# Re-partitioning of the PSUM accumulators in the MLP stage, with matching rewrites of the evacuation, the last LN2 transposes and the final LayerNorm

A Trainium2 kernel in Tile, reviewed for correctness before it was run.

## The reference

~~~python
import math
import jax, jax.numpy as jnp
from jax import lax
import numpy as np
D_MODEL = 1024
BATCH = 1
SEQ = 1024
DEPTH = 1
MEM_LEN = 256
D_MIX = D_MODEL
SSD_WIDTH = D_MIX // 2
SSD_HEAD_DIM = 64
SSD_HEADS = SSD_WIDTH // SSD_HEAD_DIM
SSD_GROUPS = 2
SSD_HEADS_PER_GROUP = SSD_HEADS // SSD_GROUPS
SSD_STATE = 128
SSD_CONV = 4
SSD_CHUNK = 128
SSD_XBC = SSD_WIDTH + 2 * SSD_GROUPS * SSD_STATE
S5_WIDTH = D_MIX // 4
S5_GROUP_CH = 16
S5_GROUPS = S5_WIDTH // S5_GROUP_CH
S5_STATE = 64
RG_WIDTH = D_MIX - SSD_WIDTH - S5_WIDTH
RG_BLOCKS = 4
RG_BLOCK_DIM = RG_WIDTH // RG_BLOCKS
RG_CONV = 4
RG_C = 8.0
XA_HEADS = 4
XA_HEAD_DIM = D_MODEL // XA_HEADS
D_FF = 4 * D_MODEL
ALPHA = (2.0 * DEPTH) ** 0.25
BETA = (8.0 * DEPTH) ** -0.25
LN_EPS = 1e-5
IN_COLS = (SSD_WIDTH, SSD_XBC, SSD_HEADS, S5_WIDTH, RG_WIDTH, RG_WIDTH)
D_IN = SSD_WIDTH + SSD_XBC + SSD_HEADS + S5_WIDTH + RG_WIDTH + RG_WIDTH
kernel_name = "hybrid_ssd_s5_rglru_deepnorm"
def layer_norm(x, g, b):
    x32 = x.astype(jnp.float32)
    mu = jnp.mean(x32, axis=-1, keepdims=True)
    var = jnp.mean(jnp.square(x32 - mu), axis=-1, keepdims=True)
    return (x32 - mu) * lax.rsqrt(var + LN_EPS) * g.astype(jnp.float32) + b.astype(jnp.float32)
def causal_dwconv(x, w, b):
    k, c = w.shape
    y = lax.conv_general_dilated(x, w[:, None, :].astype(x.dtype), window_strides=(1,),
                                 padding=[(k - 1, 0)], dimension_numbers=('NWC', 'WIO', 'NWC'),
                                 feature_group_count=c)
    return y + b.astype(x.dtype)
def _lin_combine(left, right):
    a1, b1 = left
    a2, b2 = right
    return a1 * a2, a2 * b1 + b2
def linear_scan(a, b):
    return lax.associative_scan(_lin_combine, (a, b), axis=1)[1]
def ssd_mixer(z, xbc, dt_raw, conv_w, conv_b, dt_bias, a_log, d_skip, norm_w):
    bsz, seq, _ = z.shape
    nc = seq // SSD_CHUNK
    xbc = jax.nn.silu(causal_dwconv(xbc, conv_w.astype(jnp.float32), conv_b.astype(jnp.float32)))
    xs = xbc[..., :SSD_WIDTH]
    bm = xbc[..., SSD_WIDTH:SSD_WIDTH + SSD_GROUPS * SSD_STATE]
    cm = xbc[..., SSD_WIDTH + SSD_GROUPS * SSD_STATE:]
    dt = jax.nn.softplus(dt_raw + dt_bias.astype(jnp.float32))
    a = -jnp.exp(a_log.astype(jnp.float32))
    g, hg, p, n, q = SSD_GROUPS, SSD_HEADS_PER_GROUP, SSD_HEAD_DIM, SSD_STATE, SSD_CHUNK
    xh = xs.reshape(bsz, seq, SSD_HEADS, p)
    xdt = (xh * dt[..., None]).reshape(bsz, nc, q, g, hg, p)
    adt = (dt * a).reshape(bsz, nc, q, g, hg).transpose(0, 1, 3, 4, 2)
    bc = bm.reshape(bsz, nc, q, g, n)
    cc = cm.reshape(bsz, nc, q, g, n)
    a_cs = jnp.cumsum(adt, axis=-1)
    mask = jnp.tril(jnp.ones((q, q), dtype=bool))
    seg = a_cs[..., :, None] - a_cs[..., None, :]
    lmat = jnp.exp(jnp.where(mask, seg, -jnp.inf))
    cb = jnp.einsum('bclgn,bcsgn->bcgls', cc, bc)
    y_diag = jnp.einsum('bcgls,bcghls,bcsghp->bclghp', cb, lmat, xdt)
    decay_states = jnp.exp(a_cs[..., -1:] - a_cs)
    states = jnp.einsum('bclgn,bcghl,bclghp->bcghpn', bc, decay_states, xdt)
    chunk_decay = jnp.exp(a_cs[..., -1])
    def step(s, inp):
        st, dec = inp
        return s * dec[..., None, None] + st, s
    init = jnp.zeros((bsz, g, hg, p, n), jnp.float32)
    _, prev = lax.scan(step, init, (jnp.moveaxis(states, 1, 0), jnp.moveaxis(chunk_decay, 1, 0)))
    prev = jnp.moveaxis(prev, 0, 1)
    y_off = jnp.einsum('bclgn,bcghpn,bcghl->bclghp', cc, prev, jnp.exp(a_cs))
    y = (y_diag + y_off).reshape(bsz, seq, SSD_HEADS, p) + xh * d_skip.astype(jnp.float32)[:, None]
    y = y.reshape(bsz, seq, SSD_WIDTH) * jax.nn.silu(z)
    y = y * lax.rsqrt(jnp.mean(jnp.square(y), axis=-1, keepdims=True) + LN_EPS)
    return y * norm_w.astype(jnp.float32)
def s5_mixer(u, lam_re, lam_im, log_step, b_re, b_im, c_re, c_im, d_skip, glu_w, glu_b):
    bsz, seq, _ = u.shape
    f32 = jnp.float32
    ug = u.reshape(bsz, seq, S5_GROUPS, S5_GROUP_CH).astype(jnp.complex64)
    lam = lax.complex(lam_re.astype(f32), lam_im.astype(f32))
    step = jnp.exp(log_step.astype(f32))[:, None]
    lam_bar = jnp.exp(lam * step)
    bmat = lax.complex(b_re.astype(f32), b_im.astype(f32))
    b_bar = ((lam_bar - 1.0) / lam)[..., None] * bmat
    bu = jnp.einsum('gpc,blgc->blgp', b_bar, ug)
    h = linear_scan(jnp.broadcast_to(lam_bar, bu.shape), bu)
    cmat = lax.complex(c_re.astype(f32), c_im.astype(f32))
    y = jnp.real(jnp.einsum('gcp,blgp->blgc', cmat, h)).reshape(bsz, seq, S5_WIDTH)
    y = jax.nn.gelu(y + d_skip.astype(f32) * u)
    return y * jax.nn.sigmoid(jnp.einsum('blc,ce->ble', y, glu_w.astype(f32)) + glu_b.astype(f32))
def rglru_mixer(xr, gate_in, conv_w, conv_b, wa, ba, wx, bx, lam):
    bsz, seq, _ = xr.shape
    f32 = jnp.float32
    xc = causal_dwconv(xr, conv_w.astype(f32), conv_b.astype(f32))
    xh = xc.reshape(bsz, seq, RG_BLOCKS, RG_BLOCK_DIM)
    r = jax.nn.sigmoid(jnp.einsum('blhi,hij->blhj', xh, wa.astype(f32)) + ba.astype(f32)).reshape(bsz, seq, RG_WIDTH)
    i = jax.nn.sigmoid(jnp.einsum('blhi,hij->blhj', xh, wx.astype(f32)) + bx.astype(f32)).reshape(bsz, seq, RG_WIDTH)
    log_a = -RG_C * r * jax.nn.softplus(-lam.astype(f32))
    a = jnp.exp(log_a)
    mult = jnp.sqrt(-jnp.expm1(2.0 * log_a))
    h = linear_scan(a, mult * (i * xc))
    return h * jax.nn.gelu(gate_in)
def cross_attention(x, mem, wq, wk, wv, wo):
    bsz, seq, _ = x.shape
    f32 = jnp.float32
    q = jnp.einsum('bld,de->ble', x, wq.astype(f32)).reshape(bsz, seq, XA_HEADS, XA_HEAD_DIM)
    k = jnp.einsum('bmd,de->bme', mem, wk.astype(f32)).reshape(bsz, -1, XA_HEADS, XA_HEAD_DIM)
    v = jnp.einsum('bmd,de->bme', mem, wv.astype(f32)).reshape(bsz, -1, XA_HEADS, XA_HEAD_DIM)
    s = jnp.einsum('blhd,bmhd->bhlm', q, k) * (1.0 / math.sqrt(XA_HEAD_DIM))
    pr = jax.nn.softmax(s, axis=-1)
    o = jnp.einsum('bhlm,bmhd->blhd', pr, v).reshape(bsz, seq, D_MODEL)
    return jnp.einsum('ble,ed->bld', o, wo.astype(f32))
def squared_relu_mlp(x, w1, w2):
    hdn = jnp.square(jax.nn.relu(jnp.einsum('bld,df->blf', x, w1.astype(jnp.float32))))
    return jnp.einsum('blf,fd->bld', hdn, w2.astype(jnp.float32))
def setup_inputs(seed: int = 0) -> dict:
    key = jax.random.key(seed)
    ks = iter(jax.random.split(key, 64))
    f32 = jnp.float32
    def nrm(shape, scale):
        return jax.random.normal(next(ks), shape, f32) * scale
    def uni(shape, lo, hi):
        return jax.random.uniform(next(ks), shape, f32, lo, hi)
    L = DEPTH
    x = nrm((BATCH, SEQ, D_MODEL), 1.0)
    mem = nrm((BATCH, MEM_LEN, D_MODEL), 1.0)
    dt0 = jnp.exp(uni((L, SSD_HEADS), math.log(1e-3), math.log(1e-1)))
    a_rg = uni((L, RG_WIDTH), 0.9, 0.999) ** (1.0 / RG_C)
    n_idx = jnp.arange(S5_STATE, dtype=f32)
    return {
        "x": x,
        "mem": mem,
        "w_in": nrm((L, D_MODEL, D_IN), D_MODEL ** -0.5),
        "w_out": nrm((L, D_MIX, D_MODEL), BETA * D_MIX ** -0.5),
        "ssd_conv_w": nrm((L, SSD_CONV, SSD_XBC), SSD_CONV ** -0.5),
        "ssd_conv_b": nrm((L, SSD_XBC), 0.02),
        "ssd_dt_bias": dt0 + jnp.log(-jnp.expm1(-dt0)),
        "ssd_a_log": jnp.log(uni((L, SSD_HEADS), 1.0, 16.0)),
        "ssd_d": 1.0 + nrm((L, SSD_HEADS), 0.02),
        "ssd_norm_w": 1.0 + nrm((L, SSD_WIDTH), 0.02),
        "s5_lam_re": -0.5 + nrm((L, S5_GROUPS, S5_STATE), 0.01),
        "s5_lam_im": jnp.pi * n_idx + nrm((L, S5_GROUPS, S5_STATE), 0.01),
        "s5_log_step": uni((L, S5_GROUPS), math.log(1e-3), math.log(1e-1)),
        "s5_b_re": nrm((L, S5_GROUPS, S5_STATE, S5_GROUP_CH), (2.0 * S5_GROUP_CH) ** -0.5),
        "s5_b_im": nrm((L, S5_GROUPS, S5_STATE, S5_GROUP_CH), (2.0 * S5_GROUP_CH) ** -0.5),
        "s5_c_re": nrm((L, S5_GROUPS, S5_GROUP_CH, S5_STATE), (2.0 * S5_STATE) ** -0.5),
        "s5_c_im": nrm((L, S5_GROUPS, S5_GROUP_CH, S5_STATE), (2.0 * S5_STATE) ** -0.5),
        "s5_d": nrm((L, S5_WIDTH), 1.0),
        "s5_glu_w": nrm((L, S5_WIDTH, S5_WIDTH), S5_WIDTH ** -0.5),
        "s5_glu_b": nrm((L, S5_WIDTH), 0.02),
        "rg_conv_w": nrm((L, RG_CONV, RG_WIDTH), RG_CONV ** -0.5),
        "rg_conv_b": nrm((L, RG_WIDTH), 0.02),
        "rg_wa": nrm((L, RG_BLOCKS, RG_BLOCK_DIM, RG_BLOCK_DIM), RG_BLOCK_DIM ** -0.5),
        "rg_ba": nrm((L, RG_BLOCKS, RG_BLOCK_DIM), 0.02),
        "rg_wx": nrm((L, RG_BLOCKS, RG_BLOCK_DIM, RG_BLOCK_DIM), RG_BLOCK_DIM ** -0.5),
        "rg_bx": nrm((L, RG_BLOCKS, RG_BLOCK_DIM), 0.02),
        "rg_lambda": jnp.log(a_rg / (1.0 - a_rg)),
        "ln1_g": 1.0 + nrm((L, D_MODEL), 0.02),
        "ln1_b": nrm((L, D_MODEL), 0.02),
        "xa_wq": nrm((L, D_MODEL, D_MODEL), D_MODEL ** -0.5),
        "xa_wk": nrm((L, D_MODEL, D_MODEL), D_MODEL ** -0.5),
        "xa_wv": nrm((L, D_MODEL, D_MODEL), BETA * D_MODEL ** -0.5),
        "xa_wo": nrm((L, D_MODEL, D_MODEL), BETA * D_MODEL ** -0.5),
        "ln2_g": 1.0 + nrm((L, D_MODEL), 0.02),
        "ln2_b": nrm((L, D_MODEL), 0.02),
        "mlp_w1": nrm((L, D_MODEL, D_FF), BETA * D_MODEL ** -0.5),
        "mlp_w2": nrm((L, D_FF, D_MODEL), BETA * D_FF ** -0.5),
        "ln3_g": 1.0 + nrm((L, D_MODEL), 0.02),
        "ln3_b": nrm((L, D_MODEL), 0.02),
    }
def reference(x, mem, w_in, w_out, ssd_conv_w, ssd_conv_b, ssd_dt_bias, ssd_a_log, ssd_d, ssd_norm_w,
              s5_lam_re, s5_lam_im, s5_log_step, s5_b_re, s5_b_im, s5_c_re, s5_c_im, s5_d, s5_glu_w, s5_glu_b,
              rg_conv_w, rg_conv_b, rg_wa, rg_ba, rg_wx, rg_bx, rg_lambda, ln1_g, ln1_b,
              xa_wq, xa_wk, xa_wv, xa_wo, ln2_g, ln2_b, mlp_w1, mlp_w2, ln3_g, ln3_b):
    f32 = jnp.float32
    out_dtype = x.dtype
    h = x.astype(f32)
    memf = mem.astype(f32)
    split_idx = []
    acc = 0
    for w in IN_COLS[:-1]:
        acc += w
        split_idx.append(acc)
    for l in range(DEPTH):
        proj = jnp.einsum('bld,dk->blk', h, w_in[l].astype(f32))
        z, xbc, dt_raw, u_s5, x_rg, g_rg = jnp.split(proj, split_idx, axis=-1)
        y_ssd = ssd_mixer(z, xbc, dt_raw, ssd_conv_w[l], ssd_conv_b[l], ssd_dt_bias[l], ssd_a_log[l],
                          ssd_d[l], ssd_norm_w[l])
        y_s5 = s5_mixer(u_s5, s5_lam_re[l], s5_lam_im[l], s5_log_step[l], s5_b_re[l], s5_b_im[l],
                        s5_c_re[l], s5_c_im[l], s5_d[l], s5_glu_w[l], s5_glu_b[l])
        y_rg = rglru_mixer(x_rg, g_rg, rg_conv_w[l], rg_conv_b[l], rg_wa[l], rg_ba[l], rg_wx[l], rg_bx[l],
                           rg_lambda[l])
        y = jnp.concatenate([y_ssd, y_s5, y_rg], axis=-1)
        y = jnp.einsum('ble,ed->bld', y, w_out[l].astype(f32))
        h = layer_norm(ALPHA * h + y, ln1_g[l], ln1_b[l])
        h = layer_norm(ALPHA * h + cross_attention(h, memf, xa_wq[l], xa_wk[l], xa_wv[l], xa_wo[l]),
                       ln2_g[l], ln2_b[l])
        h = layer_norm(ALPHA * h + squared_relu_mlp(h, mlp_w1[l], mlp_w2[l]), ln3_g[l], ln3_b[l])
    return h.astype(out_dtype)
_first_inputs = setup_inputs
def setup_inputs(seed=0):
    import zlib
    import numpy as np
    out = dict(_first_inputs(seed))
    spreads = {}
    factors = {'ssd_conv_b': 5.171,
     'ssd_d': 8.0,
     'ssd_norm_w': 23.274,
     's5_lam_re': 64.0,
     's5_lam_im': 64.0,
     's5_log_step': 64.0,
     's5_b_re': 64.0,
     's5_b_im': 64.0,
     's5_c_re': 64.0,
     's5_c_im': 64.0,
     's5_glu_b': 200.0,
     'rg_conv_b': 94.76,
     'rg_ba': 200.0,
     'rg_bx': 200.0,
     'ln1_g': 25.983,
     'ln1_b': 22.987,
     'ln2_g': 7.718,
     'ln2_b': 7.781,
     'ln3_g': 20.343,
     'ln3_b': 21.427,
     's5_glu_w': 43.507,
     'rg_wa': 38.392,
     'rg_wx': 21.848,
     'rg_lambda': 32.32,
     's5_d': 4.242,
     'rg_conv_w': 8.0}
    for name, (base, spread) in spreads.items():
        noise = np.random.default_rng([zlib.crc32(name.encode()), seed]).standard_normal(out[name].shape)
        drawn = base * np.exp(spread * noise) if base else spread * noise
        out[name] = __import__('jax').numpy.asarray(drawn.astype(out[name].dtype))
    for name, factor in factors.items():
        out[name] = (out[name] * factor).astype(out[name].dtype)
    return out
_narrow_inputs = setup_inputs
def setup_inputs(seed=0):
    out = dict(_narrow_inputs(seed))
    wider = {'mem': 5.27,
     's5_glu_b': 9.67,
     'ln1_g': 3.14,
     'ln1_b': 3.15,
     'xa_wq': 5.26,
     'xa_wk': 5.26,
     'xa_wv': 5.23,
     'xa_wo': 5.26,
     'ln3_g': 3.07,
     'ln3_b': 3.07}
    for name, times in wider.items():
        mean = out[name].mean()
        out[name] = (mean + times * (out[name] - mean)).astype(out[name].dtype)
    return out
_drawn_inputs = setup_inputs
def setup_inputs(seed=0):
    import zlib
    import numpy as np
    out = dict(_drawn_inputs(seed))
    spreads = {}
    factors = {}
    for name, (base, spread) in spreads.items():
        noise = np.random.default_rng([zlib.crc32(name.encode()), seed]).standard_normal(out[name].shape)
        drawn = base * np.exp(spread * noise) if base else spread * noise
        out[name] = __import__('jax').numpy.asarray(drawn.astype(out[name].dtype))
    for name, factor in factors.items():
        out[name] = (out[name] * factor).astype(out[name].dtype)
    return out
~~~

## The kernel before

This version passed the check below.

Parts that the change does not touch are left out, as marked.

~~~python
import math
from contextlib import ExitStack
import numpy as np
import concourse.bass as bass
import concourse.tile as tile
from concourse import mybir
from concourse._compat import with_exitstack
F32 = mybir.dt.float32
F32R = mybir.dt.float32r
I32 = mybir.dt.int32
AF = mybir.ActivationFunctionType
ALU = mybir.AluOpType
AX = mybir.AxisListType
PSUM = bass.MemoryType.PSUM
DRAM = bass.MemoryType.DRAM
T = 1024
D = 1024
KD = 8
NM = 256
NH = 4
FF = 4096
ALPHA = 2.0 ** 0.25
EPS = 1e-5
WG = 260
RING = 5240
RAWS = 25 * 64
PK = {}
# ... lines 28 to 33 left out
NPK = _o
RW = {}
# ... lines 36 to 39 left out
RWS = 24
@with_exitstack
def kernel_body(ctx: ExitStack, tc: tile.TileContext, xT: bass.AP, x: bass.AP, memT: bass.AP,
# ... lines 43 to 47 left out
    V, S, G, PE = nc.vector, nc.scalar, nc.gpsimd, nc.tensor
    def pool(stack, name, side, bufs=1, **kw):
        return stack.enter_context(tc.tile_pool(name=name, bufs=bufs, side=side, reuse_waits="tile", **kw))
# ... lines 51 to 65 left out
    def split(hi, lo, src, e=None):
        ins = S.copy(out=hi, in_=src)
        sub(lo, src, hi.bitcast(F32), e)
        return ins.ins
    def mm3(ps, l, r, first, last):
        PE.matmul(ps, lhsT=l[0], rhs=r[0], start=first, stop=False)
        PE.matmul(ps, lhsT=l[0], rhs=r[1], start=False, stop=False)
        PE.matmul(ps, lhsT=l[1], rhs=r[0], start=False, stop=last)
    class Weaver:
# ... lines 75 to 81 left out
        def run(self, fill, n=None, stop=None):
            for dur in fill:
# ... lines 84 to 94 left out
                if stop is not None and not self.has(stop):
                    return
        def finish(self, *tasks):
            for e in list(self.live):
                if not tasks or any(e[0] is t for t in tasks):
# ... lines 100 to 109 left out
    dram = ctx.enter_context(tc.tile_pool(name="scratch", bufs=1, space=DRAM))
    ringst = ExitStack()
    ringp = pool(ringst, "ring", "right")
    raws_ = ringp.tile([128, RAWS], F32, name="raws")[:, 0:6 * WG].rearrange("p (n k c) -> p n k c", n=3, k=2)
    ring = ringp.tile([128, RING], F32R, name="ring")[:, 0:20 * WG]
    ident = const.tile([128, 128], F32, name="ident")
    tri = const.tile([128, 128], F32, name="tri")
    ones = const.tile([128, 128], F32, name="ones")
# ... lines 118 to 147 left out
    AHEAD = 3
    const.tile([128, 16], F32, name="pad")
    A = pool(ctx, "A", "left").tile([128, 2, 2, KD, 512], F32R, name="A")
# ... lines 151 to 156 left out
    nwc = const.tile([128, 4], F32, name="nwc")
    nhalf = const.tile([128, 1], F32, name="nhalf")
# ... lines 159 to 163 left out
    zs = [zp.tile([128, 512], F32, name=f"zs{c}") for c in range(8)]
    yf = [zp.tile([128, T], F32, name=f"yf{i}") for i in range(4)]
    mps = ExitStack()
    psm = mps.enter_context(tc.tile_pool(name="psm", bufs=5, space=PSUM, reuse_waits="tile"))
    psa = mps.enter_context(tc.tile_pool(name="psa", bufs=3, space=PSUM, reuse_waits="tile"))
    def bank(p=None, nm="ps"):
        return (p or psm).tile([128, 512], F32, tag="ps", name=nm)
    mixc = ExitStack()
    mc = pool(mixc, "mixc", "right")
    pks = mc.tile([128, NPK], F32, name="pks")
    rws = mc.tile([128, RWS], F32, name="rws")
# ... lines 175 to 180 left out
    dt = mc.tile([128, 64], F32, name="dt")
    acs = mc.tile([128, 64], F32, name="acs")
    eacs = mc.tile([128, 64], F32, name="eacs")
    dec = mc.tile([128, 64], F32, name="dec")
    etot = mc.tile([128, 64], F32, name="etot")
    sp4 = mc.tile([128, 2], F32, name="sp4")
    def load_x(t, parts=1, i=0):
        xr = yf[t % 4].rearrange("p (k t) -> p k t", k=8)
        n = 8 // parts
# ... lines 190 to 239 left out
    def log1p_exp_neg(o, e, pl, n):
        w = pl.tile([128, n], F32, name="l1w")
        w2_ = pl.tile([128, n], F32, name="l1w2")
        p = pl.tile([128, n], F32, name="l1p")
# ... lines 244 to 252 left out
    def softplus(o, xin, pl, n, neg=False):
        ab = pl.tile([128, n], F32, name="spab")
        mx = pl.tile([128, n], F32, name="spmx")
# ... lines 256 to 262 left out
    BT = sd1.tile([128, 2, T], F32, name="BT")
    CT = sd1.tile([128, 2, T], F32, name="CT")
    s5st = ExitStack()
    s5 = pool(s5st, "s5", "right")
    def small(n, w=8, dty=F32):
        return s5.tile([128, w], dty, name=n)
# ... lines 269 to 271 left out
    Lr = s5.tile([128, 8, 9], F32, name="Lr")
    Li = s5.tile([128, 8, 9], F32, name="Li")
    Br = s5.tile([128, 8, 16], F32, name="Br")
    Bi = s5.tile([128, 8, 16], F32, name="Bi")
    r8 = small("r8")
    MAGIC = 12582912.0
    def w4(shape=(128, 2, 4, 128)):
        return s5.tile(list(shape), F32, tag="w4", name="w4", bufs=4)
    def tm_(w=512):
        return s5.tile([128, 576], F32, tag="tm", name="tm", bufs=2)[:, 0:w]
    def ms_():
        return s5.tile([128, 128], F32, tag="ms", name="ms", bufs=3)
# ... lines 284 to 317 left out
    def s5_params():
# ... lines 319 to 355 left out
        lt1 = s5.tile([128, 8, 4], F32, name="lt1")
        lt2 = s5.tile([128, 8, 4], F32, name="lt2")
# ... lines 358 to 406 left out
    def s5_bt(bs):
        BTq = []
        for ri in range(2):
            BT_ = s5.tile([128, 4, 128], F32, name=f"BT{ri}")
# ... lines 411 to 416 left out
    def s5_ph(q):
        a = slice(4 * q, 4 * q + 4)
        PHr, PHi = (s5.tile([128, 4, 128], F32, name=n) for n in ("PHr", "PHi"))
# ... lines 420 to 430 left out
    def s5_x(q):
        a = slice(4 * q, 4 * q + 4)
        sh = [128, 4, 9, 16]
        XR, XI = (s5.tile(sh, F32, name=n) for n in ("XR", "XI"))
# ... lines 435 to 445 left out
    scr_m = dram.tile([2, 128, 128], F32, name="scr_m")
    def s5_m(q, XR, XI):
        D = [ms_().rearrange("p (a g i) -> p a g i", a=4, g=2) for _ in range(2)]
# ... lines 449 to 465 left out
    def s5_mt(q, ms):
        MM = s5.tile([128, 8, 128], F32, name="MM")
# ... lines 468 to 478 left out
    scr_u = dram.tile([256, 8, 128], F32, name="scr_u")
# ... lines 480 to 484 left out
    def s5_load(q):
        U = w4((128, 8, 128))
# ... lines 487 to 524 left out
    scr_y = dram.tile([256, 8, 128], F32, name="scr_y")
# ... lines 526 to 544 left out
    def s5_first():
# ... lines 546 to 550 left out
        X = s5h["X", 0] = s5_x(0)
# ... lines 552 to 556 left out
    def s5_core():
        while ("MM", 0) not in s5h or "u" not in s5h:
            yield
        U = s5_load(0)
# ... lines 561 to 567 left out
        X = s5_x(1)
        PH = s5_ph(1)
# ... lines 570 to 574 left out
        MM = s5_mt(1, ms)
# ... lines 576 to 593 left out
    def wide():
        return rg.tile([128, T], F32, tag="wide", name="wide", bufs=5)
# ... lines 596 to 648 left out
    scr_a = dram.tile([64, 128], F32, name="scr_a")
    def ssd_decays():
# ... lines 651 to 653 left out
        ea = mc.tile([128, 8], F32, name="ea")
        adt = mc.tile([128, 64], F32, name="adt")
# ... lines 656 to 670 left out
        acT = mc.tile([64, 128], F32, name="acT")
# ... lines 672 to 677 left out
    W = Weaver()
# ... lines 679 to 707 left out
    xs_ = sd.tile([128, 8, 512], F32, name="xs")
    xs = [xs_[:, c, :] for c in range(8)]
    ssq = sd.tile([128, 8], F32, name="ssq")
# ... lines 711 to 713 left out
    def raw_evac(tix):
        def f(ct, b, ps):
            if b == 0:
                raws[tix + ct] = cv.tile([128, T], F32, tag="raw", name="cvraw", bufs=2)
# ... lines 718 to 725 left out
    def x_conv(p):
        xt = []
        for n in range(2):
            i = 2 * p + n
            xt.append(cv.tile([128, T], F32, tag="xsT", name="xsT", bufs=2))
# ... lines 731 to 751 left out
    def zb_evac(t, ps):
        S.activation(out=zs[t][:, 0:260], in_=ps[:, 0:260], func=AF.Silu)
    zg = z_half(izb, zb_evac)
    x1 = W.add(x_conv(1), 2)
    W.run(zg, stop=x1)
    W.finish(x1)
    cvst.close()
    mst = ExitStack()
    kvs = pool(mst, "memT", "left")
    mT = kvs.tile([128, 2, KD, NM], F32R, name="mT")
    lpst = ExitStack()
    lp = pool(lpst, "loop", "right", bufs=2)
    def hb(a, c):
        return a[:, c * 8:(c + 1) * 8].unsqueeze(2).to_broadcast([128, 8, 64])
    def v64(a):
        return a.rearrange("p (h q) -> p h q", h=8)
    scr_k = dram.tile([D, NM], F32, name="scr_k")
    scr_v = dram.tile([NM, D], F32, name="scr_v")
    def kv_proj():
        for i in range(4):
            raw = raw_tile()
            rv = raw[:, :, 0:256]
            nc.sync.dma_start(out=rv, in_=memT[i * 256:(i + 1) * 256, :].rearrange("(k p) m -> p k m", p=128))
            split(mT[:, 0, 2 * i:2 * i + 2, :], mT[:, 1, 2 * i:2 * i + 2, :], rv, G)
        for w, bases in ((wk, ik), (wv, iv)):
            for pr in range(4):
                ps = [bank(nm="kv") for _ in range(2)]
                for kh in range(4):
                    ws.need(bases[pr] + kh + AHEAD)
                    gr = ws[bases[pr] + kh]
                    for c2 in range(2):
                        for k in (2 * kh, 2 * kh + 1):
                            a_ = [gr[h][:, k % 2, c2 * 128:(c2 + 1) * 128] if w is wk
                                  else mT[:, h, k, c2 * 128:(c2 + 1) * 128] for h in range(2)]
                            b_ = [mT[:, h, k, :] if w is wk else gr[h][:, k % 2, 0:256] for h in range(2)]
                            mm3(ps[c2][:, 0:256], a_, b_, k == 0, k == 7)
                    if kh == 3:
                        for c2 in range(2):
                            kv = kvs.tile([128, 256], F32, name="kv", bufs=2)
                            S.copy(out=kv, in_=ps[c2][:, 0:256])
                            nc.sync.dma_start(out=scr_k[(pr * 2 + c2) * 128:(pr * 2 + c2 + 1) * 128, :] if w is wk
                                              else scr_v[c2 * 128:(c2 + 1) * 128, pr * 256:(pr + 1) * 256], in_=kv)
                    yield 1.3
    def gate(c):
        mul(zs[c], zs[c], xs[c])
        jk = lp.tile([128, 512], F32, tag="yo", name="yo", bufs=1)
        S.activation(out=jk, in_=zs[c], func=AF.Square, accum_out=ssq[:, c:c + 1])
        ts(ssq[:, c:c + 1], ssq[:, c:c + 1], 1.0 / 512, ALU.mult, EPS, ALU.add, e=G)
        tt(ssq[:, c:c + 1], ssq[:, c:c + 1], nhalf, ALU.pow, G)
        ts(zs[c], zs[c], ssq[:, c:c + 1], ALU.mult)
    def y_T(c):
        ps = bank(psm, "yT")
        for j in range(4):
            PE.transpose(out=ps[:, j * 128:(j + 1) * 128], in_=zs[c][:, j * 128:(j + 1) * 128], identity=ident)
        split(*[At(h, slice(0, 4), c) for h in range(2)], ps.rearrange("p (j t) -> p j t", j=4))
    def half_view(X):
        return [[X[:, h, k // 2, (k % 2) * 512:(k % 2) * 512 + 512] for k in range(8)] for h in range(2)]
    def load_half(w, dst, hf, e=None, scale=None):
        for k in range(8):
            raw = raw_tile()
            rv = raw.rearrange("p a b -> p (a b)")[:, 0:512]
            nc.sync.dma_start(out=rv, in_=w[k * 128:(k + 1) * 128, hf * 512:(hf + 1) * 512])
            if scale is not None and k < 4:
                S.activation(out=dst[0][k], in_=rv, func=AF.Copy, scale=scale[:, k:k + 1])
                stt(dst[1][k], rv, scale[:, k:k + 1], dst[0][k].bitcast(F32), ALU.mult, ALU.subtract)
            else:
                split(dst[0][k], dst[1][k], rv, e)
            yield 2.5
    def ssd_loop():
        Ls = {}
        def prep(c):
            csl = slice(c * 128, (c + 1) * 128)
            R = lp.tile([128, 8, 128], F32, name="R")
            nc.sync.dma_start(out=R, in_=scr_a[c * 8:(c + 1) * 8, :].partition_broadcast(128))
            for h in range(8):
                a_ = acs[:, c * 8 + h:c * 8 + h + 1]
                if h < 4:
                    S.activation(out=R[:, h, :], in_=R[:, h, :], func=AF.Relu, scale=-1.0, bias=a_)
                else:
                    ts(R[:, h, :], R[:, h, :], a_, ALU.subtract, 0.0, ALU.min)
            S.activation(out=R[:, 0:4, :], in_=R[:, 0:4, :], func=AF.Exp, scale=-1.0)
            S.activation(out=R[:, 4:8, :], in_=R[:, 4:8, :], func=AF.Exp)
            psb = bank(psm, "cb")
            for g in range(2):
                PE.matmul(psb[:, g * 128:(g + 1) * 128], lhsT=BT[:, g, csl], rhs=CT[:, g, csl], start=True, stop=True)
            for g in range(2):
                PE.transpose(out=psb[:, 256 + g * 128:256 + (g + 1) * 128], in_=BT[:, g, csl], identity=ident)
            CB = lp.tile([128, 2, 128], F32, name="CB", bufs=1)
            Bm = lp.tile([128, 2, 128], F32, name="Bm")
            mul(CB, psb[:, 0:256].rearrange("p (g l) -> p g l", g=2), tri.unsqueeze(1).to_broadcast([128, 2, 128]))
            S.copy(out=Bm.rearrange("p g n -> p (g n)"), in_=psb[:, 256:512])
            for g in range(2):
                mul(R[:, g * 4:g * 4 + 4, :], R[:, g * 4:g * 4 + 4, :], CB[:, g:g + 1, :].to_broadcast([128, 4, 128]))
            xdt = lp.tile([128, 512], F32, name="xdt")
            mul(v64(xdt), v64(xs[c]), hb(dt, c), G)
            xdd = None
            if c < 7:
                xdd = lp.tile([128, 512], F32, name="xdd", bufs=1)
# ... lines 850 to 855 left out
        for c in range(8):
            csl, R, Bm, xdt, xdd = nxt
            if c < 7:
                pss = bank(psa, "sst")
                for g in range(2):
                    PE.matmul(pss[:, g * 256:(g + 1) * 256], lhsT=Bm[:, g, :], rhs=xdd[:, g * 256:(g + 1) * 256], start=True,
                              stop=True)
            psy = bank(psa, "sy")
            for h in range(8):
                PE.matmul(psy[:, h * 64:(h + 1) * 64], lhsT=R[:, h, :], rhs=xdt[:, h * 64:(h + 1) * 64], start=True, stop=True)
            if c > 0:
                pso = bank(psa, "so")
                for g in range(2):
                    PE.matmul(pso[:, g * 256:(g + 1) * 256], lhsT=CT[:, g, csl], rhs=Sp[:, g * 256:(g + 1) * 256], start=True,
                              stop=True)
            if c < 7:
                Sn = lp.tile([128, 512], F32, name="Sn")
                if c == 0:
                    V.tensor_copy(out=Sn, in_=pss)
                else:
                    mul(v64(Sn), v64(Sp), hb(etot, c), G)
                    add(Sn, Sn, pss)
                Sp = Sn
            add(xs[c], psy, xs[c])
            if c > 0:
                yo = lp.tile([128, 512], F32, name="yo", bufs=1)
# ... lines 882 to 889 left out
            if c == 3:
                W.add(load_half(w_out, wv0, 0, G, nwc))
            yield (3.9 if c % 2 else 5)
        gate(6)
        gate(7)
# ... lines 895 to 902 left out
    W.run(kvg, stop=sl)
    W.finish()
    lpst.close()
    sst.close()
    bcst.close()
    mixc.close()
    bst = ExitStack()
    b1st = ExitStack()
    Bs = [pool(st, f"B{i}", "right").tile([128, 2, 4, T], F32R, name=f"B{i}") for i, st in enumerate((bst, b1st))]
    def Bv(h, k, c):
        return Bs[k // 4][:, h, k % 4, c]
    def y_split():
        for b in range(2):
            for i in range(4):
                bsl = slice(b * 512, (b + 1) * 512)
                d, y = [Bv(h, 4 + i, bsl) for h in range(2)], yf[i][:, bsl]
                if i < 2:
# ... lines 920 to 925 left out
    W.run(kvg)
    W.finish()
    mst.close()
    mps.close()
    zst.close()
    pspst = ExitStack()
    psp = pspst.enter_context(tc.tile_pool(name="psp", bufs=8, space=PSUM, reuse_waits="tile"))
    def ln_rows(pl, i):
        gb = [pl.tile([128, D], F32, name=f"ln{j}") for j in range(2)]
        for j in range(2):
            nc.scalar.dma_start(out=gb[j], in_=ln[2 * i + j].partition_broadcast(128))
        return gb
    def ln_stats(pl, v, hf, st_):
        V.bn_stats(out=st_[:, hf, :], in_=v[:, hf * 512:(hf + 1) * 512])
    def ln_apply(pl, v, st_, g_, b_, parts=1, spread=False):
        mv = pl.tile([128, 2], F32, name="bmv", bufs=2)
        V.bn_aggr(out=mv, in_=st_)
        ts(mv[:, 1:2], mv[:, 1:2], EPS, ALU.add, e=G)
        tt(mv[:, 1:2], mv[:, 1:2], nhalf, ALU.pow, G)
        if spread:
            stt(v, v, mv[:, 0:1], g_, ALU.subtract, ALU.mult)
            S.activation(out=v, in_=v, func=AF.Copy, scale=mv[:, 1:2])
            add(v, v, b_, G)
            yield slice(0, D)
            return
        cs = [slice(i * D // parts, (i + 1) * D // parts) for i in range(parts)]
        for c in cs:
            stt(v[:, c], v[:, c], mv[:, 0:1], g_[:, c], ALU.subtract, ALU.mult)
        for c in cs:
            stt(v[:, c], v[:, c], mv[:, 1:2], b_[:, c], ALU.mult, ALU.add)
            yield c
    def to_T(v, t):
        for q in range(2):
            ps = bank(psp, "xT")
            for j in range(4):
                PE.transpose(out=ps[:, j * 128:(j + 1) * 128], in_=v[:, (q * 4 + j) * 128:(q * 4 + j + 1) * 128], identity=ident)
            pv = ps.rearrange("p (j t) -> p j t", j=4)
            split(*[At(h, slice(q * 4, q * 4 + 4), t) for h in range(2)], pv)
    def proj_ln(lhs, rhs, res, R_t, pl, g_, b_, after, lag=2, load=None, mid=None):
        st_ = pl.tile([128, 8, 2, 6], F32, name="bst")
        for hf in range(2):
            hs = slice(hf * 512, (hf + 1) * 512)
            if hf == 1 and mid is not None:
                mid()
            for t in range(8):
                if hf == 0:
                    res(t, R_t[t])
                    if load is not None and t == 1:
                        drain(load)
                ps = bank(psp, f"proj{hf}")
                for k in range(8):
                    mm3(ps, lhs(k, t), [rhs[hf][h][k] for h in range(2)], k == 0, k == 7)
                stt(R_t[t][:, hs], R_t[t][:, hs], ALPHA, ps, ALU.mult, ALU.add)
                ln_stats(pl, R_t[t], hf, st_[:, t])
                if hf == 1:
                    drain(ln_apply(pl, R_t[t], st_[:, t], g_, b_))
                    if t >= lag:
                        after(t - lag, R_t[t - lag])
# ... lines 984 to 987 left out
    scr_x1 = dram.tile([T, D], F32, name="scr_x1")
    rst = ExitStack()
    rp = pool(rst, "R1", "left")
    R1 = [rp.tile([128, D], F32, name=f"R1_{t}") for t in range(8)]
    lnst = ExitStack()
    lnp = pool(lnst, "ln1", "right")
    g1, b1 = ln_rows(lnp, 0)
    def after1(t, v):
        nc.sync.dma_start(out=scr_x1[t * 128:(t + 1) * 128, :], in_=v)
        to_T(v, t)
    iq = [ws.plan(wq, pr * 256, 256, V) for pr in range(4)]
    pj1 = proj_ln(lambda k, t: [At(h, k, t) if k < 4 else Bv(h, k, slice(t * 128, (t + 1) * 128)) for h in range(2)], (wv0, wv1),
                  lambda t, r: nc.sync.dma_start(out=r, in_=x[t * 128:(t + 1) * 128, :]), R1, lnp, g1, b1, after1,
                  load=load_half(w_out, wv1, 1, None, nwc))
    next(pj1)
    def q_pair(pr):
        ps = [[bank(psp, f"q{pr}") for b in range(2)] for ct in range(2)]
        if pr == 0:
            ws.need(iq[0] + 3)
            order = [(kh, ct, b) for b in range(2) for kh in range(4) for ct in range(2)]
        else:
            order = [(kh, ct, b) for kh in range(4) for ct in range(2) for b in range(2)]
        for kh, ct, b in order:
# ... lines 1011 to 1015 left out
            if kh == 3:
                o = [Bv(h, pr * 2 + ct, slice(b * 512, (b + 1) * 512)) for h in range(2)]
                split(o[0], o[1], ps[ct][b])
            if kh == 3 and ct == 1:
                yield
    q0 = q_pair(0)
    next(q0)
    drain(pj1)
    next(q0)
    lnst.close()
    rst.close()
    for _ in q0:
        pass
    kvst = ExitStack()
    kvp = pool(kvst, "kv", "left")
    KT = kvp.tile([128, 2, KD, NM], F32R, name="KT")
    VV = kvp.tile([128, 2, 2, D], F32R, name="VV")
    for pr in range(1, 4):
        for _ in q_pair(pr):
            pass
        if pr == 2:
            for i in range(4):
                raw = raw_tile()
                rv = raw[:, :, 0:256]
                nc.sync.dma_start(out=rv, in_=scr_k[i * 256:(i + 1) * 256, :].rearrange("(k p) m -> p k m", p=128))
                split(KT[:, 0, 2 * i:2 * i + 2, :], KT[:, 1, 2 * i:2 * i + 2, :], rv)
            for i in range(4):
                raw = raw_tile()
                rv = raw[:, :, 0:256]
                nc.sync.dma_start(out=rv, in_=scr_v[:, i * 256:(i + 1) * 256].rearrange("(k p) e -> p k e", p=128))
                split(VV[:, 0, :, i * 256:(i + 1) * 256], VV[:, 1, :, i * 256:(i + 1) * 256], rv)
    atst = ExitStack()
    at = pool(atst, "att", "right")
    SC = 1.0 / 16.0
    def scores(t):
        tsl = slice(t * 128, (t + 1) * 128)
        pr_ = at.tile([128, 4, NM], F32, name="pr", bufs=3)
        nm = at.tile([128, 4], F32, name="nm", bufs=3)
        sm = at.tile([128, 4], F32, name="sm", bufs=3)
        for hp in range(2):
            ps = bank(psp, "sc")
            for h2 in range(2):
                h = hp * 2 + h2
# ... lines 1059 to 1064 left out
            for h2 in range(2):
                h = hp * 2 + h2
                S.activation(out=pr_[:, h, :], in_=pv[:, h2, :], func=AF.Exp, scale=SC, bias=nm[:, h:h + 1],
                             accum_out=sm[:, h:h + 1])
        V.reciprocal(out=sm, in_=sm)
# ... lines 1070 to 1072 left out
    def p_T(t, pr_):
        for hp in range(2):
            ps = bank(psp, "pT")
            for j in range(4):
                h, mt = hp * 2 + j // 2, j % 2
                PE.transpose(out=ps[:, j * 128:(j + 1) * 128], in_=pr_[:, h, mt * 128:(mt + 1) * 128], identity=ident)
            pv = ps.rearrange("p (j t) -> p j t", j=4)
            split(*[At(z, slice(hp * 4, hp * 4 + 4), t) for z in range(2)], pv)
    def p_v(b, h):
        ps = [bank(psp, f"pv{b}") for _ in range(2)]
        for e in range(2):
            c0 = (2 * h + e) * 128
# ... lines 1085 to 1094 left out
    wo_v = half_view(Bs[1]), half_view(Bs[0])
    for h in range(4):
        p_v(0, h)
        if h in (0, 1):
            p_T(6 + h, prs[6 + h])
        if h == 1:
            drain(load_half(wo, wo_v[0], 0))
    for h in range(4):
        p_v(1, h)
    atst.close()
    kvst.close()
    accp = pool(ctx, "acc", "left")
    acc = accp.tile([128, 8, D], F32, name="acc")
    sx = accp.tile([128, 4, 512], F32, name="sx")
    def rows_to_sx(i):
        v = sx.rearrange("p (j a) c -> p j (a c)", j=2)
        for j in range(2):
            nc.scalar.dma_start(out=v[:, j], in_=ln[2 * i + j].partition_broadcast(128))
        return v[:, 0], v[:, 1]
    g2, b2 = rows_to_sx(1)
    XT = []
    def mid2():
        b1st.close()
        XT.append(pool(ctx, "XT", "left").tile([128, 2, 2, 4, 512], F32, name="XT"))
    def xT_out(v, t, banks):
        for q in range(2):
            ps = banks(q)
            for j in range(4):
                PE.transpose(out=ps[:, j * 128:(j + 1) * 128], in_=v[:, (q * 4 + j) * 128:(q * 4 + j + 1) * 128], identity=ident)
            S.copy(out=XT[0][:, q, t // 4, :, (t % 4) * 128:(t % 4) * 128 + 128], in_=ps.rearrange("p (j t) -> p j t", j=4))
    late_banks = {}
    def after2(t, v):
        xT_out(v, t, (lambda q: late_banks["P"][:, 2 * (t - 6) + q, :]) if late_banks else (lambda q: bank(psp, "xT")))
        S.mul(out=v, in_=v, mul=ALPHA)
    pj2 = proj_ln(lambda k, t: [At(h, k, t) for h in range(2)], wo_v,
                  lambda t, r: nc.sync.dma_start(out=r, in_=scr_x1[t * 128:(t + 1) * 128, :]),
                  [acc[:, t, :] for t in range(8)], accp, g2, b2, after2, load=load_half(wo, wo_v[1], 1), mid=mid2)
    next(pj2)
    bst.close()
    ringst.close()
    pspst.close()
    X = XT[0]
    pst = ctx.enter_context(tc.tile_pool(name="pmlp", bufs=1, space=PSUM, reuse_waits="tile"))
    PS = [pst.tile([128, 4, 512], F32, name=f"P{i}") for i in range(2)]
    wrp = pool(ctx, "wraw", "right")
    wr = [wrp.tile([128, 4, 512], F32, name=f"wr{i}") for i in range(4)]
    hp_ = pool(ctx, "hid", "right")
    H = {q: hp_.tile([128, 4, 512], F32, name=f"h{q}") for q in (11, 12, 21, 22)}
    NG = FF // 1024
    HV = [slice(0, 2), slice(2, 4)]
    def each(f, *aps):
        for hv in HV:
            f(*[a[:, hv] for a in aps])
    def slot(i, side):
        return [A[:, i % 2, h, 4 * side:4 * side + 4, :] for h in range(2)]
    def sums(o, a, b, op=ALU.subtract):
        each(lambda x_, y_, z_: tt(x_, y_, z_, op), o, a, b)
    def put(i, side, src):
        each(lambda h_, l_, s_: split(h_, l_, s_), *slot(i, side), src)
    def w_quad(ph, q):
        g, dn = ph // 2, ph % 2
        a, b = q // 10 - 1, q % 10 - 1
        if dn:
            return w2[g * 1024 + b * 512:g * 1024 + b * 512 + 512, a * 512:a * 512 + 512]
        return w1[b * 512:b * 512 + 512, g * 1024 + a * 512:g * 1024 + a * 512 + 512]
    Wb = {11: wr[0], 12: wr[1], 21: wr[2], 22: wr[3]}
    nWb = {}
    def load_w(ph, q, buf):
        if ph < 2 * NG:
            nWb[q] = buf
            src = w_quad(ph, q).rearrange("(k p) c -> p k c", p=128)
            for hv in HV:
                nc.sync.dma_start(out=buf[:, hv], in_=src[:, hv])
    def Xq(q):
        return X[:, q // 10 - 1, q % 10 - 1]
    UP = [("M1", 0, True), ("M2", 1, True), ("M6", 0, False), ("M5", 1, True), ("M7", 0, False), ("M3", 1, False),
          ("M4", 0, False)]
    DN = [("M1", 0, True), ("M5", 1, True), ("M6", 0, False), ("M3", 1, False), ("M7", 0, False), ("M2", 1, True),
          ("M4", 0, False)]
    def prep(i):
        ph, s = i // 7, i % 7
        W = Wb if s else nWb
        nxt = ph + 1
        if ph % 2 == 0:
            if s == 0:
                Wb.update(nWb)
                put(i, 0, Wb[11])
                put(i, 1, Xq(11))
            elif s == 1:
                put(i, 0, W[12])
                put(i, 1, Xq(21))
                sums(W[21], W[21], W[22], ALU.add)
                sums(W[11], W[21], W[11])
                sums(sx, Xq(12), Xq(11))
                sums(H[22], Xq(22), sx)
            elif s == 2:
                put(i, 0, W[11])
                put(i, 1, H[22])
                sums(H[21], Xq(21), H[22])
            elif s == 3:
                put(i, 0, W[21])
                put(i, 1, sx)
                sums(W[21], W[22], W[11])
                sums(W[12], W[12], W[11])
                load_w(nxt, 11, W[11])
                sums(sx, Xq(22), Xq(12))
            elif s == 4:
                put(i, 0, W[21])
                put(i, 1, sx)
                load_w(nxt, 21, W[21])
            elif s == 5:
                put(i, 0, W[12])
                put(i, 1, Xq(22))
                load_w(nxt, 22, W[12])
            else:
                put(i, 0, W[22])
                put(i, 1, H[21])
                load_w(nxt, 12, W[22])
        else:
            if s == 0:
                Wb.update(nWb)
                put(i, 0, Wb[11])
                put(i, 1, H[11])
            elif s == 1:
                sums(W[21], W[21], W[22], ALU.add)
                put(i, 0, W[21])
                sums(sx, H[12], H[11])
                put(i, 1, sx)
                sums(W[11], W[21], W[11])
            elif s == 2:
                put(i, 0, W[11])
                sums(H[11], H[22], sx)
                put(i, 1, H[11])
                sums(W[21], W[12], W[11])
                sums(W[11], W[22], W[11])
            elif s == 3:
                put(i, 0, W[21])
                put(i, 1, H[22])
                load_w(nxt, 11, W[21])
            elif s == 4:
                put(i, 0, W[11])
                sums(H[12], H[22], H[12])
                put(i, 1, H[12])
                load_w(nxt, 12, W[11])
            elif s == 5:
                put(i, 0, W[12])
                put(i, 1, H[21])
                load_w(nxt, 21, W[12])
            else:
                put(i, 0, W[22])
                sums(H[11], H[21], H[11])
                put(i, 1, H[11])
                load_w(nxt, 22, W[22])
    def product(i, staggered=False):
        ph, s = i // 7, i % 7
        _, b, new = (DN if ph % 2 else UP)[s]
        P = PS[(b + ph) % 2]
        w, a = slot(i, 0), slot(i, 1)
        order = [(k, c) for c in range(4) for k in range(4)] if staggered else [(k, c) for k in range(4) for c in range(4)]
        for n, (k, c) in enumerate(order):
            cs = slice(c * 128, c * 128 + 128)
            if ph % 2:
                l, r = [z[:, k, cs] for z in a], [z[:, k] for z in w]
            else:
                l, r = [z[:, k, cs] for z in w], [z[:, k] for z in a]
            for m, (x_, y_) in enumerate(((0, 0), (0, 1), (1, 0))):
                PE.matmul(P[:, c], lhsT=l[x_], rhs=r[y_], start=new and k == 0 and m == 0, stop=k == 3 and m == 2,
                          skip_group_check=True)
            if n in (3, 7):
                yield
        return
    def relu2(h):
        each(lambda v: S.activation(out=v, in_=v, func=AF.Square), h)
    def accv(c):
        d, b = c // 10 - 1, c % 10 - 1
        return acc[:, b * 4:b * 4 + 4, d * 512:d * 512 + 512]
    DNC = [11, 22, 12, 12, 22, 11, 21]
    st3 = accp.tile([128, 8, 2, 6], F32, name="bst3")
    def post(i):
        ph, s = i // 7, i % 7
        _, b, _ = (DN if ph % 2 else UP)[s]
        P = PS[(b + ph) % 2]
        last = ph == 2 * NG - 1
        if ph % 2 == 0:
            if s in (0, 2, 3):
                each(lambda o, p_: S.copy(out=o, in_=p_), H[{0: 11, 2: 12, 3: 22}[s]], P)
            elif s == 6:
                each(lambda o, p_: S.activation(out=o, in_=p_, func=AF.Relu), H[21], P)
                relu2(H[21])
            else:
                h = H[{1: 11, 4: 22, 5: 12}[s]]
                sums(h, h, P, ALU.add)
                each(lambda v: S.activation(out=v, in_=v, func=AF.Relu), h)
                relu2(h)
        elif not (last and s in (3, 4, 5, 6)):
            a = accv(DNC[s])
            sums(a, a, P, ALU.add)
        else:
            d, b = DNC[s] // 10 - 1, DNC[s] % 10 - 1
            ds = slice(d * 512, d * 512 + 512)
            for c in range(4):
                t = b * 4 + c
                add(acc[:, t, ds], acc[:, t, ds], P[:, c])
                V.bn_stats(out=st3[:, t, d, :], in_=acc[:, t, ds])
                if s in (4, 6):
                    for cs in ln_apply(accp, acc[:, t, :], st3[:, t], *gb3, parts=2, spread=t != 3):
                        nc.sync.dma_start(out=out[t * 128:(t + 1) * 128, cs], in_=acc[:, t, cs])
    N = 14 * NG
    for q in (11, 12, 21, 22):
        load_w(0, q, Wb[q])
    prep(0)
    late_banks["P"] = PS[1]
    pr = product(0)
    next(pr)
    next(pj2)
    next(pr)
    drain(pj2)
    drain(pr)
    prep(1)
    for i in range(1, N):
        post(i - 1)
        if i + 1 < N:
            prep(i + 1)
        if i == N - 5:
            gb3 = rows_to_sx(2)
        drain(product(i, i == N - 1))
    post(N - 1)
_OUTS = [((1, 1024, 1024), "float32")]
def _lay_out(i):
    def one(n):
        return np.asarray(i[n])[0]
    def chan(a):
        a = a.reshape(a.shape[0], -1)
        return a.reshape(-1, 128, a.shape[1]).transpose(1, 0, 2).reshape(128, -1)
    parts = {
        "cw": chan(one("ssd_conv_w").T), "cb": chan(one("ssd_conv_b")), "rcw": chan(one("rg_conv_w").T),
        "rcb": chan(one("rg_conv_b")), "rba": chan(one("rg_ba").reshape(-1)), "rbx": chan(one("rg_bx").reshape(-1)),
        "rlam": chan(one("rg_lambda")), "glub": chan(one("s5_glu_b")), "lre": chan(one("s5_lam_re").reshape(-1)),
        "lim": chan(one("s5_lam_im").reshape(-1)), "lst": chan(np.repeat(one("s5_log_step"), 64)),
        "br": chan(one("s5_b_re").reshape(-1, 16)), "bi": chan(one("s5_b_im").reshape(-1, 16)),
        "cr": chan(one("s5_c_re").transpose(0, 2, 1).reshape(-1, 16)),
        "ci": chan(one("s5_c_im").transpose(0, 2, 1).reshape(-1, 16)), "nw": chan(one("ssd_norm_w")),
    }
    pkv = np.concatenate([parts[n] for n in PK], axis=1)
    rws = np.concatenate([one(n) for n in ("ssd_dt_bias", "ssd_a_log", "ssd_d", "s5_d")])
    w = one("w_in")
    cols = [w[:, 260:512], w[:, 1536:1544], w[:, 1544:1800], w[:, 1800:2312], w[:, 1024:1536], w[:, 512:1024], w[:, 0:260]]
    xx = np.asarray(i["x"])[0]
    return {
        "xT": xx.T, "x": xx, "memT": np.asarray(i["mem"])[0].T, "w_in": np.concatenate(cols, axis=1), "w_out": one("w_out"),
        "pk": pkv, "rows": rws, "glu_w": one("s5_glu_w"), "rg_wa": one("rg_wa"), "rg_wx": one("rg_wx"),
        "ln": np.stack([one(n) for n in ("ln1_g", "ln1_b", "ln2_g", "ln2_b", "ln3_g", "ln3_b")]),
# ... lines 1347 to 1349 left out
def kernel(**inputs):
# ... lines 1351 to 1356 left out
    for name, a in _lay_out(inputs).items():
        a = np.ascontiguousarray(a)
        arrays[f"in_{name}_dram"] = a
        args.append(nc.dram_tensor(f"in_{name}_dram", a.shape, _mybir.dt.from_np(a.dtype), kind="ExternalInput").ap())
    for i, (shape, dtype) in enumerate(_OUTS):
        dt = _mybir.dt.from_np(np.dtype(dtype))
        args.append(nc.dram_tensor(f"out_{i}_dram", shape, dt, kind="ExternalOutput").ap()[0])
# ... lines 1364 to 1368 left out
~~~

## The change

The two four-bank accumulators of the MLP products become sets of smaller PSUM tiles: two two-bank tiles per accumulator for most of the stage, and four one-bank tiles per accumulator in the last down phase. Evacuation can then start, and the next product can reuse banks, at a finer grain. The last LN2 transposes go through the same tiles with one wider copy each. The last residual add is separated from the statistics and output work, so the closing LayerNorm overlaps later products.

~~~diff
--- before.py
+++ after.py
@@ -1115,28 +1115,41 @@
     XT = []
     def mid2():
         b1st.close()
         XT.append(pool(ctx, "XT", "left").tile([128, 2, 2, 4, 512], F32, name="XT"))
-    def xT_out(v, t, banks):
-        for q in range(2):
-            ps = banks(q)
-            for j in range(4):
-                PE.transpose(out=ps[:, j * 128:(j + 1) * 128], in_=v[:, (q * 4 + j) * 128:(q * 4 + j + 1) * 128], identity=ident)
-            S.copy(out=XT[0][:, q, t // 4, :, (t % 4) * 128:(t % 4) * 128 + 128], in_=ps.rearrange("p (j t) -> p j t", j=4))
-    late_banks = {}
+    def turn(ps, v, q):
+        for j in range(4):
+            PE.transpose(out=ps[:, j * 128:(j + 1) * 128], in_=v[:, (q * 4 + j) * 128:(q * 4 + j + 1) * 128], identity=ident)
     def after2(t, v):
-        xT_out(v, t, (lambda q: late_banks["P"][:, 2 * (t - 6) + q, :]) if late_banks else (lambda q: bank(psp, "xT")))
+        o = XT[0][:, :, t // 4, :, (t % 4) * 128:(t % 4) * 128 + 128]
+        if late:
+            ps = late[t - 6]
+            for q in range(2):
+                turn(ps[:, q], v, q)
+            S.copy(out=o, in_=ps.rearrange("p q (j t) -> p q j t", j=4))
+        else:
+            for q in range(2):
+                ps = bank(psp, "xT")
+                turn(ps, v, q)
+                S.copy(out=o[:, q], in_=ps.rearrange("p (j t) -> p j t", j=4))
         S.mul(out=v, in_=v, mul=ALPHA)
+    late = []
     pj2 = proj_ln(lambda k, t: [At(h, k, t) for h in range(2)], wo_v,
                   lambda t, r: nc.sync.dma_start(out=r, in_=scr_x1[t * 128:(t + 1) * 128, :]),
                   [acc[:, t, :] for t in range(8)], accp, g2, b2, after2, load=load_half(wo, wo_v[1], 1), mid=mid2)
     next(pj2)
     bst.close()
     ringst.close()
     pspst.close()
     X = XT[0]
-    pst = ctx.enter_context(tc.tile_pool(name="pmlp", bufs=1, space=PSUM, reuse_waits="tile"))
-    PS = [pst.tile([128, 4, 512], F32, name=f"P{i}") for i in range(2)]
+    PS = []
+    def sets(n):
+        if PS:
+            pmst.close()
+        pl = pmst.enter_context(tc.tile_pool(name=f"pmlp{n}", bufs=1, space=PSUM, reuse_waits="tile"))
+        PS[:] = [[pl.tile([128, 4 // n, 512], F32, name="P") for _ in range(n)] for _ in range(2)]
+    pmst = ExitStack()
+    sets(2)
     wrp = pool(ctx, "wraw", "right")
     wr = [wrp.tile([128, 4, 512], F32, name=f"wr{i}") for i in range(4)]
     hp_ = pool(ctx, "hid", "right")
     H = {q: hp_.tile([128, 4, 512], F32, name=f"h{q}") for q in (11, 12, 21, 22)}
@@ -1156,9 +1169,9 @@
         a, b = q // 10 - 1, q % 10 - 1
         if dn:
             return w2[g * 1024 + b * 512:g * 1024 + b * 512 + 512, a * 512:a * 512 + 512]
         return w1[b * 512:b * 512 + 512, g * 1024 + a * 512:g * 1024 + a * 512 + 512]
-    Wb = {11: wr[0], 12: wr[1], 21: wr[2], 22: wr[3]}
+    Wb = {11: wr[3], 12: wr[2], 21: wr[1], 22: wr[0]}
     nWb = {}
     def load_w(ph, q, buf):
         if ph < 2 * NG:
             nWb[q] = buf
@@ -1251,19 +1264,20 @@
         P = PS[(b + ph) % 2]
         w, a = slot(i, 0), slot(i, 1)
         order = [(k, c) for c in range(4) for k in range(4)] if staggered else [(k, c) for k in range(4) for c in range(4)]
         for n, (k, c) in enumerate(order):
+            w_ = 4 // len(P)
+            o = P[c // w_][:, c % w_]
             cs = slice(c * 128, c * 128 + 128)
             if ph % 2:
                 l, r = [z[:, k, cs] for z in a], [z[:, k] for z in w]
             else:
                 l, r = [z[:, k, cs] for z in w], [z[:, k] for z in a]
             for m, (x_, y_) in enumerate(((0, 0), (0, 1), (1, 0))):
-                PE.matmul(P[:, c], lhsT=l[x_], rhs=r[y_], start=new and k == 0 and m == 0, stop=k == 3 and m == 2,
+                PE.matmul(o, lhsT=l[x_], rhs=r[y_], start=new and k == 0 and m == 0, stop=k == 3 and m == 2,
                           skip_group_check=True)
-            if n in (3, 7):
+            if n in (5, 11):
                 yield
-        return
     def relu2(h):
         each(lambda v: S.activation(out=v, in_=v, func=AF.Square), h)
     def accv(c):
         d, b = c // 10 - 1, c % 10 - 1
@@ -1273,38 +1287,37 @@
     def post(i):
         ph, s = i // 7, i % 7
         _, b, _ = (DN if ph % 2 else UP)[s]
         P = PS[(b + ph) % 2]
-        last = ph == 2 * NG - 1
-        if ph % 2 == 0:
-            if s in (0, 2, 3):
-                each(lambda o, p_: S.copy(out=o, in_=p_), H[{0: 11, 2: 12, 3: 22}[s]], P)
-            elif s == 6:
-                each(lambda o, p_: S.activation(out=o, in_=p_, func=AF.Relu), H[21], P)
-                relu2(H[21])
+        w_ = 4 // len(P)
+        for n, p_ in enumerate(P):
+            c = slice(n * w_, n * w_ + w_)
+            if ph % 2 == 0:
+                h = H[(11, 11, 12, 22, 22, 12, 21)[s]][:, c]
+                if s in (0, 2, 3):
+                    S.copy(out=h, in_=p_)
+                    continue
+                if s == 6:
+                    S.activation(out=h, in_=p_, func=AF.Relu)
+                else:
+                    add(h, h, p_)
+                    S.activation(out=h, in_=h, func=AF.Relu)
+                S.activation(out=h, in_=h, func=AF.Square)
             else:
-                h = H[{1: 11, 4: 22, 5: 12}[s]]
-                sums(h, h, P, ALU.add)
-                each(lambda v: S.activation(out=v, in_=v, func=AF.Relu), h)
-                relu2(h)
-        elif not (last and s in (3, 4, 5, 6)):
-            a = accv(DNC[s])
-            sums(a, a, P, ALU.add)
-        else:
-            d, b = DNC[s] // 10 - 1, DNC[s] % 10 - 1
-            ds = slice(d * 512, d * 512 + 512)
-            for c in range(4):
-                t = b * 4 + c
-                add(acc[:, t, ds], acc[:, t, ds], P[:, c])
-                V.bn_stats(out=st3[:, t, d, :], in_=acc[:, t, ds])
-                if s in (4, 6):
-                    for cs in ln_apply(accp, acc[:, t, :], st3[:, t], *gb3, parts=2, spread=t != 3):
-                        nc.sync.dma_start(out=out[t * 128:(t + 1) * 128, cs], in_=acc[:, t, cs])
+                a = accv(DNC[s])[:, c]
+                add(a, a, p_)
+    def finish(s):
+        for c in range(4):
+            d, t = DNC[s] // 10 - 1, (DNC[s] % 10 - 1) * 4 + c
+            V.bn_stats(out=st3[:, t, d, :], in_=acc[:, t, d * 512:d * 512 + 512])
+            if d:
+                for cs in ln_apply(accp, acc[:, t, :], st3[:, t], *gb3, parts=2, spread=t != 3):
+                    nc.sync.dma_start(out=out[t * 128:(t + 1) * 128, cs], in_=acc[:, t, cs])
     N = 14 * NG
     for q in (11, 12, 21, 22):
         load_w(0, q, Wb[q])
     prep(0)
-    late_banks["P"] = PS[1]
+    late[:] = PS[1]
     pr = product(0)
     next(pr)
     next(pj2)
     next(pr)
@@ -1312,14 +1325,20 @@
     drain(pr)
     prep(1)
     for i in range(1, N):
         post(i - 1)
+        if i == N - 7:
+            sets(4)
         if i + 1 < N:
             prep(i + 1)
+        if i > N - 4:
+            finish((i - 1) % 7)
         if i == N - 5:
             gb3 = rows_to_sx(2)
         drain(product(i, i == N - 1))
     post(N - 1)
+    finish(6)
+    pmst.close()
 _OUTS = [((1, 1024, 1024), "float32")]
 def _lay_out(i):
     def one(n):
         return np.asarray(i[n])[0]
~~~

## The check

The check is the build for the chip, then a run in the instruction-level simulator with its race detector on. The run must end, and the outputs must be finite and agree with the reference within bounds. The ways it can end:

A. it passes
B. a data race: two accesses to the same memory (SBUF, PSUM or DRAM) that nothing orders, a PSUM bank conflict among them
C. a semaphore race: a wait that different increments can meet, or an increment or clear that is not ordered with a wait and can change what the wait sees
D. deadlock or hang: instructions wait on each other for ever, whether the build finds the cycle, the simulator stops, or the run times out
E. NaN or inf turns up in an output or on the way
F. wrong values: finite, but they differ from the reference by more than the check allows
G. a read of memory that was never written or still holds another tile's data, or an access out of bounds
H. the build refuses the kernel: no space, an operand or instruction that the hardware rules do not allow, or a check of the builder such as low-precision accumulation
I. the chip stops the program with an error

## The review, before the run

**Accumulator allocation (highest risk).** The old code made two tiles with distinct names, `name=f"P{i}"`, in a `bufs=1` pool. The new code is `PS[:] = [[pl.tile([128, 4 // n, 512], F32, name="P") for _ in range(n)] for _ in range(2)]`, in a pool that also says `bufs=1`.

No `tag` is passed, so the tag falls back to the name. The rest of the kernel depends on that rule:
- `kvs.tile([128, 256], F32, name="kv", bufs=2)` rotates over many calls.
- `lp.tile([128, 8, 128], F32, name="R")` rotates over eight chunks.
- Tiles that live together (`zs{c}`, `wr{i}`, `h{q}`) get different names.

With n=2, four tiles share tag `P` and one slot of two banks. With n=4, eight tiles share one slot of one bank. The intended footprint is all eight banks in both cases. The pool reserves two banks, then one, so nothing complains about space.

**Trace of the first product.** `product(0)` uses `PS[0]`, with `w_ = 2`.
- At k=0, c=0 and c=1 write `PS[0][0]`, which takes the only slot.
- c=2 is the first write of `PS[0][1]` and needs that slot back.
- `PS[0][0]` is released only after its last accessor. It is used until `post(48)`, just before `sets(4)` at i=49.

Reordering cannot help, because the later users of `PS[0][0]` depend on `PS[0][1]`:
- Operand slots alternate in `A[:, i % 2, ...]`, so `put(2, ...)` must wait for every matmul of `product(0)`, including those into `PS[0][1]`.
- The down products read `H[11][:, 2:4]`, which `post` fills from the second tile.

The cycle is: first write of `PS[0][1]`, release of `PS[0][0]`, its later accesses, operands that need `PS[0][1]`. `late[:] = PS[1]` adds two more waiters on the slot. The scheduler should find no progress at build time.

**Switch to `sets(4)`.** It follows `post(48)`, the last reader of the old set, and `prep(50)` touches no PSUM. In phase 7, M1 (b=0) and M5 (b=1) both start new sums, so no partial sum is carried across. The switch point is sound apart from the shared tag.

**Matmul flags.** Each `c` maps to its own bank through `P[c // w_][:, c % w_]`. `start` is set once per bank at k=0, m=0 of a new product, so no open group in the same bank loses its bits.

**Late transposes.** `late[t - 6]` has entries for t=6 and 7. Each is `[128, 2, 512]`, rearranged to `[128, 2, 4, 128]`, the shape of `o`. `PS[1]` is next used by product 1, after `drain(pj2)`.

**post.** The tuple `(11, 11, 12, 22, 22, 12, 21)` reproduces the old targets for s=0..6. Each add has one PSUM input. GpSimd is not asked to read PSUM.

**finish.** With N=56 it runs for s=3, 4, 5 at i=53, 54, 55, then for s=6. These are the final updates of blocks 12, 22, 11, 21. Statistics for d=0 precede d=1 for the same rows. `gb3` is set at i=51, and the last `sx` read by an operand is in `prep(51)`, issued earlier.

**Weight buffers.** `Wb` is only permuted, and `load_w(0, q, Wb[q])` follows it.

**Numerics and initialisation.** The arithmetic is the same as before. No unwritten read was found.

**Least trusted place:** the tile allocation inside `sets`. It would pass only if same-named tiles in a `bufs=1` pool had separate slots, which contradicts how `R`, `kv` and `bmv` are used.

Chances: A 6%, B 1%, C 1%, D 87%, E 0.5%, F 1%, G 1.5%, H 1.5%, I 0.5%.

Forecast: D.

## The result

The version deadlocked.

~~~text
DeadlockException: Deadlock detected!
Tile P_5964 (needed by I-6004, InstMatmult from kernel.py::1276) is waiting for a slot of tag 'P' (without tag= or offset=, a tile's tag is its name) of pool 'pmlp2' (bufs=1); all of that tag's slots are held by P_5963.
If the tiles on a line above must be live at the same time, raise bufs= for their tag or give some of them another tag.
  line 1383, in kernel: with _tile.TileContext(nc) as tc:
~~~

## The repair

A later version passed the same check. Against the failing version:

~~~diff
--- before.py
+++ after.py
@@ -1140,19 +1140,19 @@
     bst.close()
     ringst.close()
     pspst.close()
     X = XT[0]
     PS = []
     def sets(n):
         if PS:
             pmst.close()
         pl = pmst.enter_context(tc.tile_pool(name=f"pmlp{n}", bufs=1, space=PSUM, reuse_waits="tile"))
-        PS[:] = [[pl.tile([128, 4 // n, 512], F32, name="P") for _ in range(n)] for _ in range(2)]
+        PS[:] = [[pl.tile([128, 4 // n, 512], F32, tag=f"P{i}{j}", name="P") for j in range(n)] for i in range(2)]
     pmst = ExitStack()
     sets(2)
     wrp = pool(ctx, "wraw", "right")
     wr = [wrp.tile([128, 4, 512], F32, name=f"wr{i}") for i in range(4)]
     hp_ = pool(ctx, "hid", "right")
     H = {q: hp_.tile([128, 4, 512], F32, name=f"h{q}") for q in (11, 12, 21, 22)}
     NG = FF // 1024
     HV = [slice(0, 2), slice(2, 4)]
     def each(f, *aps):
~~~

## Why

**Fault.** The new allocation gives all accumulator tiles of a set one tag and one slot:

`pl = pmst.enter_context(tc.tile_pool(name=f"pmlp{n}", bufs=1, space=PSUM, reuse_waits="tile"))`
`PS[:] = [[pl.tile([128, 4 // n, 512], F32, name="P") for _ in range(n)] for _ in range(2)]`

As the message says, "without tag= or offset=, a tile's tag is its name". `sets(2)` therefore makes four tiles of tag `P` for one slot. The old code used `name=f"P{i}"`, so its two tiles had two tags.

**Code order.**
1. `sets(2)` calls `tile()` in the order `PS[0][0]`, `PS[0][1]`, `PS[1][0]`, `PS[1][1]`. No slot is taken yet.
2. `product(0)` has ph=0 and b=0, so `P = PS[0]` and `w_ = 2`. With the order `for k in range(4) for c in range(4)`, c=0 and c=1 come first. Their three matmuls each write `PS[0][0]`, which takes the slot.
3. At c=2, `o = P[c // w_][:, c % w_]` is `PS[0][1]`. The seventh matmul of the product is its first write, and it precedes the first `yield`, at n=5.

**Who waits.** `PS[0][0]` is the earlier tile and holds the slot. `PS[0][1]` is the later one and waits for its release, which comes only after the last access to `PS[0][0]`. Those accesses include `post(0)` and, for example, `product(2)` (M6, b=0).

`product(2)` reads operands that `put(2, ...)` writes into `A[:, i % 2, ...]`. That is the same half that `product(0)` reads, so the put must follow all matmuls of `product(0)`, including those into `PS[0][1]`. The circle is closed, and reordering does not open it.

**The message.** It names pool `pmlp2`, hence n=2, and an `InstMatmult` at line 1276. Counting from the hunk header `+1264`, that line is `PE.matmul(o, ...)` in `product`. This fits P_5963 as `PS[0][0]` and P_5964 as `PS[0][1]`. The mapping is inferred from code order, since the message does not give list positions.

**Repair.** The one changed line adds `tag=f"P{i}{j}"`. With n=2 there are four tags of two banks each. With n=4 there are eight tags of one bank each. Both make eight banks, which is all of PSUM, so `bufs=1` stays right. Each tile of a set now has its own slot, and no tile waits for the release of another tile of the same set. `name="P"` may stay, because the explicit tag decides.

This is a cure: the tiles really must be live together, and now they are. The repaired version passed the check, and this line is the only difference.

It follows that the other parts of the change were not at fault: the `late` transposes, the rewritten `post`, `finish`, the order in `Wb`, the `yield` points, and the close and reopen of the pool in `sets(4)`.

**Not settled.** The failing version reports only the n=2 set. By the same line, the eight tiles of `pmlp4` would share one slot too and should also block, but no run shows it. Raising `bufs=` to 4 and 8 for tag `P` instead should also give enough slots (not run).

## On a chip

Nothing reached a chip: the build stopped while giving out slots, so this version has no program that could do harm there. The number of banks is no obstacle to the intended layout, since by the code it needs exactly the eight PSUM banks that the Trainium skill's PSUM page lists, and the repaired version with that layout built and passed in the simulator; no run on a chip is shown.

## The review in hindsight

The review forecast D, and the cause it named is the one the message reports. The deciding step was: "No `tag` is passed, so the tag falls back to the name." It confirmed this from other tiles of the kernel (`R`, `kv`) that rotate under one name. It then compared the count of tiles with the count of slots: four tiles on one slot for n=2.

It went one necessary step further. A shared slot alone need not deadlock, because a later tile may simply wait for an earlier one to be released. The review showed that the release of `PS[0][0]` depends on work that needs `PS[0][1]`, through the alternating halves of `A` and through `H[11][:, 2:4]`. It also placed the stall at c=2 of the first product, which agrees with the pool and source line in the message.

One remark goes beyond what the run shows: "`late[:] = PS[1]` adds two more waiters on the slot." The message lists only one waiting tile. The remark follows from the code, and the deadlock stands without it.

## What to carry to other kernels

When one tile is split into a list of smaller ones, compare the number of tiles with the same tag or name that must be live together against `bufs`. Without an explicit tag or `offset=`, a constant name inside a comprehension puts every element under one tag, so with `bufs=1` all of them share a single slot, even when the total would fit in PSUM. Then ask whether the earlier tile's last access depends on the later tile's first write: if it does and the tag has no other slot to give, the wait never ends; if the tiles must be live at the same time, raising `bufs` for their tag or giving some of them another tag can cure it.
